# A change to a kernel

A Trainium2 kernel in raw Bass. Each change is traced through the code before it is run; then its result is given, and at the end why.

## The inputs

From the reference program:

~~~python
D_MODEL = 1024
BATCH = 1
SEQ = 1024
DEPTH = 1
DEC_BATCH = 8
DEC_SEQ = 1
PAST_LEN = 8192
PAGE_SIZE = 128
EPS = 1e-6
POOL_GROUPS = 4
POOL_IN = D_MODEL // 2
POOL_GC = POOL_IN // POOL_GROUPS
POOL_OUT_GC = D_MODEL // POOL_GROUPS
POOL_WINDOWS = (2, 4, 8, 16)
POOL_HIST = max(POOL_WINDOWS) - 1
RET_HEADS = 4
RET_DK = D_MODEL // 8
RET_DV = D_MODEL // RET_HEADS
RET_CHUNK = 128
ROPE_BASE = 10000.0
N_GROUPS = 4
EXPERTS_PER_GROUP = 8
N_EXPERTS = N_GROUPS * EXPERTS_PER_GROUP
TOP_K_EXPERT = 2
D_EXPERT = D_MODEL // 4
MOE_BLOCK = 128
QK_W = RET_HEADS * RET_DK
V_W = RET_HEADS * RET_DV
IN_SPLITS = (POOL_IN, POOL_IN + QK_W, POOL_IN + 2 * QK_W, POOL_IN + 2 * QK_W + V_W, POOL_IN + 2 * QK_W + V_W + D_MODEL)
IN_WIDTH = POOL_IN + 2 * QK_W + V_W + 2 * D_MODEL
kernel_name = 'hybrid_pool_retention_hmoe_step'
_drawn_inputs = setup_inputs
def setup_inputs(seed: int = 0) -> dict:
    key = jax.random.key(seed)
    ks = jax.random.split(key, 18)
    def nrm(k, shape, scale):
        return jax.random.normal(k, shape, jnp.float32) * scale
    return {
        'x_prompt': nrm(ks[0], (BATCH, SEQ, D_MODEL), 1.0),
        'x_sample': nrm(ks[1], (DEC_BATCH, DEC_SEQ, D_MODEL), 1.0),
        'state_pool': nrm(ks[2], (DEPTH, DEC_BATCH, POOL_HIST, POOL_IN), 1.0),
        'state_ret': nrm(ks[3], (DEPTH, DEC_BATCH, RET_HEADS, RET_DK, RET_DV), 0.5),
        'g_mix': 1.0 + nrm(ks[4], (DEPTH, D_MODEL), 0.05),
        'w_in': nrm(ks[5], (DEPTH, D_MODEL, IN_WIDTH), D_MODEL ** -0.5),
        'w_pool': nrm(ks[6], (DEPTH, POOL_GROUPS, POOL_GC, POOL_OUT_GC), POOL_GC ** -0.5),
        'pool_scale': 1.0 + nrm(ks[7], (DEPTH, D_MODEL), 0.1),
        'ret_gn': 1.0 + nrm(ks[8], (DEPTH, D_MODEL), 0.05),
        'w_out': nrm(ks[9], (DEPTH, D_MODEL, D_MODEL), D_MODEL ** -0.5),
        'g_ffn': 1.0 + nrm(ks[10], (DEPTH, D_MODEL), 0.05),
        'w_grp': nrm(ks[11], (DEPTH, D_MODEL, N_GROUPS), D_MODEL ** -0.5),
        'w_exp': nrm(ks[12], (DEPTH, D_MODEL, N_GROUPS, EXPERTS_PER_GROUP), D_MODEL ** -0.5),
        'w1': nrm(ks[13], (DEPTH, N_EXPERTS, D_MODEL, D_EXPERT), D_MODEL ** -0.5),
        'w3': nrm(ks[14], (DEPTH, N_EXPERTS, D_MODEL, D_EXPERT), D_MODEL ** -0.5),
        'w2': nrm(ks[15], (DEPTH, N_EXPERTS, D_EXPERT, D_MODEL), D_EXPERT ** -0.5),
        'g_final': 1.0 + nrm(ks[16], (D_MODEL,), 0.05),
    }
def setup_inputs(seed=0):
    import zlib
    import numpy as np
    out = dict(_drawn_inputs(seed))
    spreads = {}
    factors = {}
    for name, (base, spread) in spreads.items():
        noise = np.random.default_rng([zlib.crc32(name.encode()), seed]).standard_normal(out[name].shape)
        drawn = base * np.exp(spread * noise) if base else spread * noise
        out[name] = __import__('jax').numpy.asarray(drawn.astype(out[name].dtype))
    for name, factor in factors.items():
        out[name] = (out[name] * factor).astype(out[name].dtype)
    return out
~~~

## The kernel

This version passes the check below. Parts that the changes do not touch are left out, as marked.

~~~python
from contextlib import ExitStack
import numpy as np
import concourse.bass as bass
from concourse import mybir
F32 = mybir.dt.float32
F32R = mybir.dt.float32r
BF16 = mybir.dt.bfloat16
I32 = mybir.dt.int32
ALU = mybir.AluOpType
ACT = mybir.ActivationFunctionType
AX = mybir.AxisListType.X
P = 128
D = 1024
KT = D // P
SEQ, NB, NTOK = 1024, 8, 1032
NT = 9
CH = SEQ // P
TC = NTOK // 3
H = 4
DV = 256
# ... lines 21 to 25 left out
NE, EPG, FE = 32, 8, 256
SPILL = 16
NBLK = NE + SPILL
SLOTS = 3
# ... lines 30 to 32 left out
def shape_constants():
# ... lines 34 to 43 left out
    scale = P ** -0.5
# ... lines 45 to 81 left out
class Region:
    def __init__(self, nc, start, size):
        self.nc, self.at, self.end, self.where = nc, start, start + size, {}
    def place(self, name, shape, dtype):
        t = self.nc.alloc_sbuf_tensor_at(name, list(shape), dtype, offset=self.at)
        self.where[name] = self.at
        self.at += -(-int(np.prod(shape[1:])) * 4 // 32) * 32
        assert self.at <= self.end, (name, self.at - self.end)
        return t
class Steps:
    def __init__(self, eng, sem, carrier=None):
        self.eng, self.sem, self.carrier, self.base, self.n = eng, sem, carrier, 0, 0
    def do(self, ins):
        ins.then_inc(self.sem, 1)
        self.n += 1
        self.eng.wait_ge(self.sem, self.base + self.n)
        if self.carrier is not None:
            self.eng.sem_inc(self.carrier, 1)
# ... lines 100 to 121 left out
def step_kernel(nc, x_prompt, x_sample, state_pool, state_ret, g_mix, w_in, w_pool, pool_scale, ret_gn,
                w_out, g_ffn, w_grp, w_exp, w1, w3, w2, g_final, c_cs, c_hc, c_misc,
                y_prompt, y_sample, pool_p, ret_p, pool_s, ret_s):
    w_in = w_in[0].rearrange("(k p) n -> p k n", p=P)
    w_out = w_out[0].rearrange("(k p) n -> p k n", p=P)
    x_p = x_prompt[0]
# ... lines 128 to 134 stand in the diff
        banks = [ctx.enter_context(nc.psum_tensor(f"bank{i}", [P, 512], F32)) for i in range(8)]
        base = -(-nc.sbuf_base // 32) * 32
        size = (nc.sbuf_top - base) // 32 * 32
        ctx.enter_context(nc.sbuf_tensor("arena", [P, size // 4], F32))
        whole = Region(nc, base, size)
# ... lines 140 to 144 left out
        at_W = whole.at
# ... lines 146 to 183 left out
        x2 = rh.place("x2", [P, NT, D], F32)
# ... lines 185 to 191 left out
        rc = Region(nc, at_small, whole.end - at_small)
        xr = [rc.place(f"x_again{i}", [P, D], F32) for i in range(2)]
        h2 = [rc.place(f"h2_{i}", [P, D], F32) for i in range(2)]
        h2T = [rc.place(f"h2T{i}", [P, KT, P], F32) for i in range(2)]
# ... lines 196 to 209 stand in the diff
        pair_w = rc.place("pair_w", [P, NT, 2], F32)
# ... lines 211 to 218 stand in the diff
        rc.at += NT * NE * 2
        before_b = nc.alloc_sbuf_tensor_at("before_b", [P, NT + 1, NE], BF16, offset=rc.at)
        rc.at += (NT + 1) * NE * 2
        count_b = nc.alloc_sbuf_tensor_at("count_b", [P, 2, P], BF16, offset=rc.at)
        rc.at += 2 * P * 2
# ... lines 224 to 231 left out
        rs_ = Region(nc, rm.where[f"w13_{SLOTS - 1}"], 4 * 2 * KT * FE)
        ov_wide = rs_.place("ov_wide", [P, NE, 8], F32)
        ov_w = rs_.place("ov_w", [P, SPILL, NE], F32)
        ov_tmp = rs_.place("ov_tmp", [P, 2 * NT, NE], F32)
        ov_t8 = rs_.place("ov_t8", [P, 2 * NT, 8], F32)
# ... lines 237 to 244 stand in the diff
        w2_hi = rr.place("w2_hi", [P, 4, 512], F32R)
        rx = Region(nc, at_small, whole.end - at_small)
        xg = [rx.place(f"xg{i}", [P, D], F32) for i in range(SLOTS)]
        yb = [rx.place(f"y{i}", [P, D], F32) for i in range(2)]
        xT = [[rx.place(f"xT_{n}{i}", [P, KT, P], F32R) for n in ("hi", "lo")] for i in range(2)]
        aT = [[rx.place(f"aT_{n}{i}", [P, 2, P], F32R) for n in ("hi", "lo")] for i in range(2)]
        sig = [rx.place(f"sig{i}", [P, FE], F32) for i in range(2)]
# ... lines 252 to 259 stand in the diff
        HX, TX = 27, 36
        STAT, MEAN, VAR, GUESS, HALF, TMP, NOW, GCOL, EPSC, GFCOL = 48, 54, 55, 56, 57, 58, 60, 72, 80, 84
# ... lines 262 to 277 left out
        const_in = [sem("const_in_a"), sem("const_in_b")]
        rows_in = [sem(f"rows_in{t}") for t in range(NT)]
        raw_in = [sem(f"raw_in{i}") for i in range(3)]
        misc_in = sem("misc_in")
        gains_in = sem("gains_in")
        wvg_in = [sem(f"wvg_in{j}") for j in range(3)]
        ss_in = [sem(f"sample_state_in{i}") for i in range(2)]
        ss_out = [sem(f"sample_state_out{i}") for i in range(2)]
        st_out, u_out, fixed_out = sem("state_out"), sem("u_out"), sem("fixed_out")
        wo_in = [sem(f"w_out_in{k}") for k in range(3, KT)]
# ... lines 288 to 293 stand in the diff
        xg_in = [sem(f"xg_in{i}") for i in range(SLOTS)]
        part_out = [sem(f"part_out{i}") for i in range(SLOTS)]
        y_out = sem("y_out")
        mix_out = [sem(f"mixed_out{i}") for i in range(2)]
        by_pe = {n: sem(n) for n in (
# ... lines 299 to 302 left out
        by_act = {n: sem(n) for n in (
            "sq_done", "h_hi", "w_hi", "u_ev", "hist_ev", "ut_ev", "kz_ev", "v_ev", "sig_done",
            "m_hi", "sq2_done", "h2a_ev", "exp_done", "up_hi", "down_hi", "xT_hi_ev", "sig2_done", "aT_hi_ev",
            "y_ev", "sq3_done",
            "root_done", "root2_done", "root3_done")}
        by_dve = {n: sem(n) for n in (
# ... lines 309 to 318 stand in the diff
        steps_dve, steps_f, steps_front = sem("steps_dve"), sem("steps_f"), sem("steps_front")
        steps_c, steps_gate, steps_spill = sem("steps_c"), sem("steps_gate"), sem("steps_spill")
        carrier = {n: sem(f"carry_{n}") for n in ("pool", "sp", "dve")}
# ... lines 322 to 324 left out
        def after(n):
            return max(n, 0) + 1 if isinstance(n, int) else n + 1
        def carried(eng, who):
            eng.sem_inc(carrier[who], 1)
# ... lines 329 to 343 left out
        def is_first(t, n):
            return isinstance(t, int) and t < n
# ... lines 346 to 381 left out
        ROUND = 2 * SLOTS
# ... lines 383 to 391 left out
        def uses(s, g):
            return 2 * g + s // SLOTS + 1
        MAIN_USES = [len(range(s, NE, SLOTS)) for s in range(SLOTS)]
# ... lines 395 to 399 left out
        def spilled(eng, step, build=None):
            eng.wait_ge(S["spill_known"], after(1))
            many = eng.value_load(spill[0:1, 2 * SPILL:2 * SPILL + 1], min_val=0, max_val=SPILL)
            with eng.If(many > 0):
                if build is not None:
                    build()
                eng.wait_ge(S["spill_built"], after(1))
                with eng.Fori(0, SPILL) as i:
                    live = eng.value_load(spill[0:1, bass.ds(i, 1)], min_val=0, max_val=1)
                    with eng.If(live > 0):
                        step(NE + i, i)
                    eng.nop()
                eng.nop()
        ORDER = [CH] + list(range(CH))
        def rows_of(n):
# ... lines 415 to 424 stand in the diff
                sp.wait_ge(S["ct_mm"], after(2 * (t - 1)))
            sp.wait_ge(mix_out[s], 16 * ((5 - s) * (H - 1) + 1) + 16 * (t // 2))
            if t == CH:
                sp.dma_start(mi[s][0:NB, :], mixed_d[SEQ:NTOK, :]).then_inc(mi_in[s], 16)
            else:
                sp.dma_start(mi[s][:, :], mixed_d[t * P:(t + 1) * P, :]).then_inc(mi_in[s], 16)
        def load_x(sp, t):
# ... lines 432 to 434 left out
            if t == CH:
                sp.dma_start(xr[s][0:NB, :], x_s).then_inc(xr_in[s], 16)
# ... lines 437 to 450 left out
        def stage_c_sp(sp):
            sp.wait_ge(S["sum_done"], after(9 * H))
            sp.dma_start(gffn_b[:, :], g_ffn[0:1, :].to_broadcast([P, D])).then_inc(route_in, 16)
# ... lines 454 to 478 left out
            sp.dma_start(gfin_b[:, :], g_final.unsqueeze(0).to_broadcast([P, D])).then_inc(gains_in, 16)
# ... lines 480 to 482 left out
            def more(b, i):
                sp.wait_ge(S["down_used"], after(4 * b))
                carried(sp, "sp")
                e = sp.value_load(spill[0:1, bass.ds(i + SPILL, 1)], min_val=0, max_val=NE - 1)
                up_weights(sp, e, 0)
                down_weights(sp, e, 0)
            spilled(sp, more)
# ... lines 490 to 498 stand in the diff
                    sp.wait_ge(S["y_done"], after(n + 1 + half.start // 512))
                    sp.dma_start(dst[:, half], x2[rows_of(n), t, half]).then_inc(y_out, 16)
            sp.wait_ge(y_out, 16 * (NT + 1))
        def stage_c_act(act):
            act.wait_ge(S["v_mm"], after(9 * H))
            round_wout_rest(act, range(3, 4))
            def high(t):
                s = t % 2
                for b in range(2):
                    act.wait_ge(S["ct_mm"], after(2 * t + b + 1))
                    act.wait_ge(S["w_mm"], after(t - 1))
                    act.activation(mT[s][0][:, 4 * b:4 * b + 4, :].rearrange("p k n -> p (k n)"), banks[b][:, :],
                                   ACT.Copy).then_inc(S["m_hi"], 1)
# ... lines 512 to 533 left out
            def up_high(b, s, g, k):
                if k == 0:
                    act.wait_ge(w13_in[s % SLOTS], 32 * uses(s, g))
# ... lines 537 to 539 left out
                act.activation(hi, whole_w, ACT.Copy).then_inc(S["up_hi"], 1)
            def down_high(b, slot, used, j):
                if j == 0:
                    act.wait_ge(w2_in[slot], 16 * used)
                act.wait_ge(S["down_used"], after(4 * (b - 1) + j + 1))
                whole_w, hi, _ = down_piece(slot, j)
                act.activation(hi, whole_w, ACT.Copy).then_inc(S["down_hi"], 1)
            def x_high(b, s2):
                for n in range(2):
# ... lines 549 to 551 left out
                    act.activation(xT[s2][0][:, 4 * n:4 * n + 4, :].rearrange("p k n -> p (k n)"), banks[n][:, :],
                                   ACT.Copy).then_inc(S["xT_hi_ev"], 1)
            def sigmoid(b, s2):
                act.wait_ge(S["up_used"], after(KT * (b + 1)))
                act.wait_ge(S["a_done"], after(b - 1))
                act.activation(sig[s2][:, :], banks[2 + s2][:, 0:FE], ACT.Sigmoid).then_inc(S["sig2_done"], 1)
            def a_high(b, s2):
                act.wait_ge(S["at_mm"], after(b + 1))
                act.wait_ge(S["down_used"], after(4 * (b - 1)))
# ... lines 561 to 570 stand in the diff
            def step_m(b, s, g):
                last = isinstance(b, int) and b == NE - 1
                if not last:
# ... lines 574 to 597 left out
            def more(b, i):
                act.wait_ge(w13_in[0], 32 * (MAIN_USES[0] + i + 1))
                for k in range(KT):
                    act.wait_ge(S["up_used"], after(KT * (b - 1) + k + 1))
                    whole_w, hi, _ = up_piece(0, k)
                    act.activation(hi, whole_w, ACT.Copy).then_inc(S["up_hi"], 1)
# ... lines 604 to 608 left out
                for s in range(1, SLOTS):
                    act.wait_ge(part_out[s], 16 * MAIN_USES[s])
                act.wait_ge(part_out[0], 16 * (MAIN_USES[0] + i))
                y_out_of_psum(b, 0)
            spilled(act, more)
# ... lines 614 to 620 stand in the diff
                for a, b in NORM_GROUPS:
                    if b == n + 1:
                        act.wait_ge(S["sq3_done"], after(b))
# ... lines 624 to 628 left out
        def stage_c_pe(pe, last_samples):
            pe.wait_ge(S["sig_done"], after(9 * H))
            def mixed_over(t):
                s = t % 2
                for b in range(2):
# ... lines 634 to 636 left out
                    for j in range(4):
                        mm = pe.transpose(banks[b][:, j * P:(j + 1) * P], mi[s][:, (4 * b + j) * P:(4 * b + j + 1) * P],
                                          ident)
                    mm.then_inc(S["ct_mm"], 1)
            def out_product(t, ks):
# ... lines 642 to 645 left out
                for k in ks:
                    if t == 0:
                        pe.wait_ge(S["w_lo"], after(WOUT0 + (2 * k + 2 if k < 3 else 4 + k)))
                    for xi, wi in ((0, 0), (0, 1), (1, 0)):
                        for n in range(2):
                            mm = pe.matmul(banks[4 - 2 * s + n][:, :], mT[s][xi][:, k, :],
# ... lines 652 to 657 left out
            def x2_over(t, b):
# ... lines 659 to 664 left out
                for j in range(4):
                    k = 4 * b + j
                    mm = pe.transpose(out[:, j * P:(j + 1) * P], x2[:, t, k * P:(k + 1) * P], ident)
                mm.then_inc(S["t2_mm"], 1)
            def router(t):
# ... lines 670 to 675 left out
                for k in range(KT):
                    mm = pe.matmul(banks[7][:, at:at + 36], h2T[t % 2][:, k, :], wr[:, k, :], start=(k == 0),
                                   stop=(k == KT - 1))
                mm.then_inc(S["l_mm"], 1)
            def count(t):
# ... lines 681 to 683 left out
                mm = pe.matmul(banks[7][:, at:at + NE], count_b[:, 0, :], both_b[:, t, :], start=True, stop=(t == 0))
                if t > 0:
                    pe.wait_ge(S["before_done"], after(t))
                    mm = pe.matmul(banks[7][:, at:at + NE], count_b[:, 1, :], before_b[:, t, :], start=False, stop=True)
                mm.then_inc(S["count_mm"], 1)
            def listing(t):
                pe.wait_ge(S["hot_done"], after(t + 1))
                for j in range(2):
                    for a in range(2):
                        mm = pe.matmul(banks[2][:, 0:NE], slot_hot[:, t, j, :], planes[:, t, a, j, :],
# ... lines 694 to 731 left out
            pe.matmul(banks[7][:, TOTAL:TOTAL + NE], count_b[:, 1, :], before_b[:, NT, :], start=True, stop=True)\
                .then_inc(S["count_mm"], 1)
# ... lines 734 to 740 stand in the diff
                pe.wait_ge(xg_in[slot], 16 * used)
                view = xg[slot][:, :].rearrange("p (d k) -> p k d", k=KT)
                for n in range(2):
                    pe.wait_ge(S["xT_lo_ev"], after(2 * (b - 1) + n + 1))
                    for j in range(4):
                        mm = pe.transpose(banks[n][:, j * P:(j + 1) * P], view[:, 4 * n + j, :], ident)
                    mm.then_inc(S["xt2_mm"], 1)
            def up(b, slot, s2):
                pe.wait_ge(S["a_done"], after(b - 1))
                out = banks[2 + s2][:, :].rearrange("p (j f) -> p j f", j=2)
                for k in range(KT):
                    if k % 4 == 0:
                        pe.wait_ge(S["xT_lo_ev"], after(2 * b + k // 4 + 1))
                    pe.wait_ge(S["up_lo"], after(KT * b + k + 1))
                    _, hi, lo = up_piece(slot, k)
                    mm = three(pe, out, [t[:, k, :] for t in xT[s2]], [hi, lo], k == 0, k == KT - 1)
                    mm.then_inc(S["up_used"], 1)
            def a_over(b, s2):
                pe.wait_ge(S["a_done"], after(b + 1))
                pe.wait_ge(S["aT_lo_ev"], after(b))
                view = aa[s2][:, :].rearrange("p (f i) -> p i f", i=2)
                for i in range(2):
                    mm = pe.transpose(banks[4][:, i * P:(i + 1) * P], view[:, i, :], ident)
                mm.then_inc(S["at_mm"], 1)
            def down(b, slot, s2):
                pe.wait_ge(S["aT_lo_ev"], after(b + 1))
                pe.wait_ge(S["y_ev"], after(2 * b))
                for j in range(4):
                    pe.wait_ge(S["down_lo"], after(4 * b + j + 1))
                    _, hi, lo = down_piece(slot, j)
# ... lines 771 to 778 stand in the diff
                    down(b - 1, (s - 1) % SLOTS, (s - 1) % 2)
                a_over(b, s % 2)
# ... lines 781 to 797 left out
        def stage_c_dve(dve):
# ... lines 799 to 804 left out
            def along(v, n):
                return v.unsqueeze(2).to_broadcast([P, v.shape[1], n])
# ... lines 807 to 811 left out
            def norm(t):
# ... lines 813 to 899 left out
            dve.wait_ge(S["list_mm"], after(1))
            do(dve.tensor_scalar(idx_pair[:, 0:NE], banks[2][:, 0:NE], 4096.0, None, ALU.add))
            do(dve.tensor_scalar(idx_tok[:, 0:NE], idx_pair[:, 0:NE], 1, None, ALU.logical_shift_right))
            dve.sem_inc(S["routed"], 1)
# ... lines 904 to 908 left out
            def pair_weights():
                total, pg, e12 = vec[:, 2, :], vec[:, 7, :], vec[:, 6, :]
                dve.wait_ge(S["exp_done"], after(2))
                dve.tensor_reduce(pg, e4[:, :, :], AX, ALU.add)
                do(dve.tensor_scalar(total, e12, 1.0, None, ALU.add))
                dve.reciprocal(pg, pg)
# ... lines 915 to 920 stand in the diff
                dve.wait_ge(S["up_hi"], after(KT * b + k + 1))
                whole_w, hi, lo = up_piece(slot, k)
                dve.tensor_tensor(lo, whole_w, hi, ALU.subtract).then_inc(S["up_lo"], 1)
            def down_low(b, slot, j):
                dve.wait_ge(S["down_hi"], after(4 * b + j + 1))
                whole_w, hi, lo = down_piece(slot, j)
                dve.tensor_tensor(lo, whole_w, hi, ALU.subtract).then_inc(S["down_lo"], 1)
            def x_low(b, s2):
                for n in range(2):
                    dve.wait_ge(S["xT_hi_ev"], after(2 * b + n + 1))
                    hi, lo = (t[:, 4 * n:4 * n + 4, :].rearrange("p k n -> p (k n)") for t in xT[s2])
                    dve.tensor_tensor(lo, banks[n][:, :], hi, ALU.subtract).then_inc(S["xT_lo_ev"], 1)
            def gate(b, s2):
                steps_g.round_(start, b, 1)
                dve.wait_ge(S["sig2_done"], after(b + 1))
                dve.wait_ge(S["a_done"], after(b))
                steps_g.do(dve.tensor_tensor(act1[:, :], banks[2 + s2][:, 0:FE], sig[s2][:, :], ALU.mult))
                dve.wait_ge(S["at_mm"], after(b - 1))
                dve.tensor_tensor(aa[s2][:, :], banks[2 + s2][:, FE:2 * FE], act1[:, :], ALU.mult)\
                    .then_inc(S["a_done"], 1)
            def a_low(b, s2):
                dve.wait_ge(S["aT_hi_ev"], after(b + 1))
                hi, lo = (t[:, :, :].rearrange("p i n -> p (i n)") for t in aT[s2])
                dve.tensor_tensor(lo, banks[4][:, 0:2 * P], hi, ALU.subtract).then_inc(S["aT_lo_ev"], 1)
            def step_m(b, s, g):
                last = isinstance(b, int) and b == NE - 1
                if not last:
# ... lines 948 to 953 stand in the diff
                    x_low(b + 1, (s + 1) % 2)
# ... lines 955 to 964 stand in the diff
            dve.wait_ge(S["count_mm"], after(NT + 1))
            thr = misc[:, THR:THR + 8]
            st.do(dve.tensor_tensor(ov_wide[:, :, :], along(banks[7][:, TOTAL:TOTAL + NE], 8),
                                    thr.unsqueeze(1).to_broadcast([P, NE, 8]), ALU.is_gt))
            st.do(dve.tensor_reduce(ov_vec[:, 0, 0:1], ov_wide[:, :, :].rearrange("p e k -> p (e k)"), AX, ALU.add))
            dve.tensor_copy(spill[:, 2 * SPILL:2 * SPILL + 1], ov_vec[:, 0, 0:1]).then_inc(S["spill_known"], 1)
            def spill_list():
# ... lines 972 to 985 left out
                st.do(dve.tensor_tensor(blk, blk, q, ALU.add))
                st.do(dve.tensor_scalar(q, q, 1.0, None, ALU.min))
                st.do(dve.tensor_tensor(blk, blk, q, ALU.mult))
                hot = ov_planes[:, :, 0:SPILL]
                st.do(dve.tensor_tensor(hot, iota[:, 1:SPILL + 1].unsqueeze(1).to_broadcast([P, 2 * NT, SPILL]),
# ... lines 991 to 996 stand in the diff
                                        along(iota[:, 0:SPILL], NE), ALU.is_le))
                st.do(dve.tensor_reduce(ov, ov_w[:, :, :], AX, ALU.add) if NE == SPILL else
                      dve.tensor_reduce(ov[:, 0:SPILL], ov_w[:, :, :], AX, ALU.add))
                st.do(dve.tensor_scalar(spill[:, SPILL:2 * SPILL], ov[:, 0:SPILL], NE - 1.0, None, ALU.min))
# ... lines 1001 to 1006 stand in the diff
                st.do(dve.tensor_tensor(idx_pair[:, NE:NBLK], gap, pair, ALU.add))
                st.do(dve.tensor_scalar(idx_tok[:, NE:NBLK], idx_pair[:, NE:NBLK], 1, None, ALU.logical_shift_right))
                dve.sem_inc(S["spill_built"], 1)
            def more(b, i):
                for k in range(KT):
                    up_low(b, 0, k)
                x_low(b, 0)
                gate(b, 0)
                a_low(b, 0)
                for j in range(4):
# ... lines 1017 to 1029 stand in the diff
                    dve.scalar_tensor_tensor(out=x2[r, t, half], in0=x2[r, t, half], scalar=small[r, RS + n:RS + n + 1],
                                             in1=gfin_b[r, half], op0=ALU.mult, op1=ALU.mult)\
# ... lines 1032 to 1040 stand in the diff
                else:
                    scale_rows(n)
        def stage_c_pool(pool):
            for t in range(NT):
                s = t % 2
# ... lines 1046 to 1095 stand in the diff
            for s in range(SLOTS):
                pool.wait_ge(part_out[s], 16 * MAIN_USES[s])
            pool.sem_inc(S["parts_ready"], 1)
        @block.sync
        def _(sp):
            begin(sp, by_sp)
            def load_tile(t):
                sp.dma_start(xall[:, t, :], x_p[t * P:(t + 1) * P, :]).then_inc(rows_in[t], 16)
# ... lines 1104 to 1118 left out
            sp.dma_start(xall[0:P - NB, CH, :], x_p[LAST:SEQ, :]).then_inc(rows_in[CH], 16)
            sp.dma_start(xall[P - NB:P, CH, :], x_s).then_inc(rows_in[CH], 16)
# ... lines 1121 to 1124 left out
            for j in range(3):
                col = (1536, 2560, 3584)[j]
                sp.dma_start(wvg_raw[:, j, :, :], w_in[:, :, col:col + DV]).then_inc(wvg_in[j], 16)
            sp.dma_start(gn_b[:, :], ret_gn[0:1, :].to_broadcast([P, D])).then_inc(gains_in, 16)
# ... lines 1129 to 1214 left out
        def _(act):
# ... lines 1216 to 1223 left out
            def high_group(g, ks):
                at = group_cols(g)
                for k in ks:
                    act.wait_ge(S["xt_mm"], after(KT * g + k + 1))
                    act.activation(hT[0][:, k, at], turned(g, k)[:, 0:at.stop - at.start], ACT.Identity,
                                   scale=small[:, GCOL + k:GCOL + k + 1]).then_inc(S["h_hi"], 1)
# ... lines 1230 to 1261 left out
            def head(h, first, last):
# ... lines 1263 to 1293 left out
                for c in range(NT):
# ... lines 1295 to 1300 left out
                    act.activation(kz[c % 2][lo:P, :], banks[4][lo:P, 0:P], ACT.Copy if c == CH else ACT.Identity,
                                   scale=P ** -0.5 if c == CH else head_col(0)).then_inc(S["kz_ev"], 1)
# ... lines 1303 to 1324 left out
        def _(pe):
# ... lines 1326 to 1328 left out
            def h_over(g):
                for ks in (range(0, 6), range(6, KT)):
                    for t in range(3 * g, 3 * g + 3) if g < 2 else (CH, 6, 7):
# ... lines 1332 to 1334 left out
                        for k in ks:
                            pe.wait_ge(S["h_lo"], after(KT * g + k - 5))
                            mm = pe.transpose(turned(g, k)[:, at:at + P], xall[:, t, k * P:(k + 1) * P], ident)
                            if t % 3 == 2 if g < 2 else t == 7:
                                mm.then_inc(S["xt_mm"], 1)
            def attend_samples(h, n):
                def grow(g):
                    pe.wait_ge(S["s_upd"], after(4 * h + g - 1))
                    for i in range(2):
                        mm = pe.matmul(banks[2 + g % 2][:, i * DV:(i + 1) * DV], kblk[Q3:P, 2 * g + i, :],
                                       vb[0][Q3:P, :], start=True, stop=True)
                    mm.then_inc(S["skv_mm"], 1)
                def read(g):
                    pe.wait_ge(S["s_upd"], after(4 * h + g + 1))
                    for i in range(2):
                        b = 2 * g + i
                        mm = pe.matmul(banks[6][Q3:P, 0:DV], qm[:, b, :], sst[g % 2][:, i, :],
# ... lines 1352 to 1366 left out
            def first_products():
                for i, (j, tc) in enumerate(FIRST):
# ... lines 1369 to 1376 left out
                    for k in range(KT):
# ... lines 1378 to 1381 left out
                        mm = three(pe, out, [w[:, j, k, :] for w in wuqk],
# ... lines 1383 to 1388 left out
            def head(h, first):
                if first:
                    first_products()
                for n in range(9 if not first else 0):
# ... lines 1393 to 1403 left out
                    for k in range(KT):
                        mm = three(pe, out, [w[:, j, k, :] for w in wuqk],
# ... lines 1406 to 1704 left out
                    pool.tensor_tensor(mixed[s][:, :], onorm[:, :], pgate[:, :], ALU.add).then_inc(S["sum_done"], 1)
# ... lines 1706 to 1733 left out
        args.append(nc.dram_tensor(name, a.shape, _mybir.dt.from_np(a.dtype), kind="ExternalInput").ap())
# ... lines 1735 to 1739 left out
~~~

## The check

Each version is built for the chip and then run in the instruction-level simulator with its race detector on. The run must end, and the outputs must be finite and agree with the reference within bounds. A version can fail by a data race, a semaphore race, a deadlock, NaN or inf, wrong values, a read of memory that it has not written, or a refusal by the build. The simulator fills memory that was never written with NaN and refuses most reads of bytes that still belong to an earlier tile. The race detector takes semaphore waits and drains, with what follows from them, as order. Queue order serves between TensorE's matmuls and transposes, except in the row-tile case below; on another engine it does not order a compute instruction's write after an earlier compute instruction's read, whatever the distance. It also counts as data races, when nothing orders them, two engines on one PSUM bank and 32-partition quadrant, reads included; two matmuls from different row tiles of one tiling mode into one bank and quadrant; and two Pool instructions in which different Q7 cores both read or both write the same 16 partitions, the cores being counted from each operand's start partition. A wait on an engine's compute instruction covers its earlier compute instructions. Most reads of SBUF or PSUM bytes last written under another tensor's name are refused, padding included.

## Change 1, to the kernel above

~~~diff
--- before.py
+++ after.py
@@ -128,7 +128,7 @@
     x_s = x_sample.rearrange("b o d -> (b o) d")
     mixed_d = nc.dram_tensor("mixed_d", [NTOK, D], F32).ap()
     h2_d = nc.dram_tensor("h2_d", [NTOK, D], F32).ap()
-    part_d = nc.dram_tensor("part_d", [2 * NTOK, D], F32).ap()
+    sum_d = nc.dram_tensor("sum_d", [NTOK, D], F32).ap()
     with ExitStack() as ctx:
         def sem(name):
             return ctx.enter_context(nc.semaphore(name))
@@ -196,14 +196,14 @@
         junk_c = rc.place("junk_c", [P, D], F32)
         gffn_b = rc.place("gffn_b", [P, D], F32)
         wr = rc.place("w_router", [P, KT, 36], F32)
+        slot_hot = nc.alloc_sbuf_tensor_at("slot_hot", [P, NT, 2, P], BF16, offset=rc.at)
+        rc.at += NT * 2 * P * 2
         pick_s = rc.place("pick_scratch", [P, 48], F32)
         wide = rc.place("wide", [P, NE], F32)
         tmp_pos = rc.place("tmp_pos", [P, 2, NE], F32)
         gffn8 = rc.place("gffn8", [P, P], F32)
         planes = nc.alloc_sbuf_tensor_at("planes", [P, NT, 2, 2, NE], BF16, offset=rc.at)
         rc.at += NT * 2 * 2 * NE * 2
-        slot_hot = nc.alloc_sbuf_tensor_at("slot_hot", [P, NT, 2, P], BF16, offset=rc.at)
-        rc.at += NT * 2 * P * 2
         rc.at = max(rc.at, at_small + 4 * (3 * D + 2 * D + 4 * D + 4 * FE + 5 * FE))
         vec = rc.place("vec", [P, 8, NT], F32)
         e4 = rc.place("e4", [P, NT, 4], F32)
@@ -211,8 +211,12 @@
         idx_tok = rc.place("idx_tok", [P, NBLK], I32)
         idx_pair = rc.place("idx_pair", [P, NBLK], I32)
         spill = rc.place("spill", [P, 2 * SPILL + 1], I32)
-        icol = [rc.place(f"icol{i}", [P, 1], I32) for i in range(SLOTS)]
-        jcol = [rc.place(f"jcol{i}", [P, 1], I32) for i in range(SLOTS)]
+        icol = [rc.place(f"icol{i}", [P, 1], I32) for i in range(2 * SLOTS)]
+        slot_w = rc.place("slot_w", [P, NBLK], F32)
+        w_split = rc.place("w_split", [P, 2 * NT, 3], F32)
+        w_rest = rc.place("w_rest", [P, 2 * NT], F32)
+        w_bf = nc.alloc_sbuf_tensor_at("w_bf", [P, 2 * NT], BF16, offset=rc.at)
+        rc.at += -(-2 * NT * 2 // 32) * 32
         chosen = rc.place("chosen", [P, 2 * NT, NE], F32)
         pos = rc.place("pos", [P, 2 * NT], F32)
         both_b = nc.alloc_sbuf_tensor_at("both_b", [P, NT, NE], BF16, offset=rc.at)
@@ -237,8 +241,8 @@
         ov_vec = rs_.place("ov_vec", [P, 8, NBLK], F32)
         ov_hot = nc.alloc_sbuf_tensor_at("ov_hot", [P, 2 * NT, P], BF16, offset=rs_.at)
         rs_.at += 2 * NT * P * 2
-        ov_planes = nc.alloc_sbuf_tensor_at("ov_planes", [P, 2 * NT, 3 * SPILL], BF16, offset=rs_.at)
-        rs_.at += 2 * NT * 3 * SPILL * 2
+        ov_planes = nc.alloc_sbuf_tensor_at("ov_planes", [P, 2 * NT, 6 * SPILL], BF16, offset=rs_.at)
+        rs_.at += 2 * NT * 6 * SPILL * 2
         assert rs_.at <= rs_.end
         rr = Region(nc, at_rest, at_hT + 2 * KT * NTOK * 4 - at_rest)
         w13_hi = rr.place("w13_hi", [P, KT, 2, FE], F32R)
@@ -252,8 +256,7 @@
         act1 = rx.place("act1", [P, FE], F32)
         aa = [rx.place(f"a{i}", [P, FE], F32) for i in range(2)]
         assert rx.at <= rc.where["vec"], (rx.at, rc.where["vec"])
-        rf = Region(nc, at_W, 2 * 3 * KT * (P + DV) * 4)
-        parts = [rf.place(f"parts{i}", [P, 2, D], F32) for i in range(NT)]
+        w_planes = nc.alloc_sbuf_tensor_at("w_planes", [P, 2 * NT, 3, NE], BF16, offset=rx.where["y1"])
         gfin_b = rc.place("gfin_b", [P, D], F32)
         junk_f = rc.place("junk_f", [P, D], F32)
         SS, MS, RS = 0, 9, 18
@@ -288,6 +291,7 @@
         mi_in = [sem(f"mixed_in{i}") for i in range(2)]
         xr_in = [sem(f"x_again_in{i}") for i in range(2)]
         h2_out = [sem(f"h2_out{i}") for i in range(2)]
+        x2_out = sem("x2_out")
         route_in = sem("router_weights_in")
         w13_in = [sem(f"w13_in{i}") for i in range(SLOTS)]
         w2_in = [sem(f"w2_in{i}") for i in range(SLOTS)]
@@ -309,10 +313,10 @@
             "zeroed", "normed", "g_col", "now_ready", "h_lo", "w_lo", "qk_ev", "wp_ready", "pool_ready", "scm_done", "qx_done",
             "state_new", "rstd_done", "o_used", "on_ready", "pg_ready", "kblk_done", "qm_done", "s_upd",
             "m_lo", "x2_done", "h2_done", "h2b_ev", "wr_done", "exp_ready", "chosen_done", "before_done",
-            "hot_done", "routed", "spill_known", "spill_hot", "spill_built", "up_lo", "down_lo", "xT_lo_ev", "a_done", "aT_lo_ev", "x3_done",
+            "hot_done", "routed", "spill_known", "spill_hot", "spill_built", "up_lo", "down_lo", "xT_lo_ev", "a_done", "aT_lo_ev", "slot_w",
             "y_done")}
         by_pool = {n: sem(n) for n in (
-            "sgn_done", "sum_done", "icol_done", "jcol_done",
+            "sgn_done", "sum_done", "icol_done",
             "parts_ready")}
         by_sp = {n: sem(n) for n in ("head_stored",)}
         S = {**by_pe, **by_act, **by_dve, **by_pool, **by_sp}
@@ -415,10 +419,9 @@
             return slice(0, NB if ORDER[n] == CH else P)
         def halves_of(n):
             return (slice(0, D),) if n < NT - 1 else (slice(0, 512), slice(512, D))
-        NORM_GROUPS = ((0, 6), (6, 8), (8, 9))
-        TAIL = [("add", n) for n in range(7)] + [("norm", 0)] + [("scale", n) for n in range(3)] \
-            + [("add", 7), ("add", 8), ("norm", 1)] + [("scale", n) for n in (3, 4)] + [("norm", 2)] \
-            + [("scale", n) for n in range(5, 9)]
+        NORM_GROUPS = ((0, 2), (2, 5), (5, 9))
+        TAIL = [step for g, (a, b) in enumerate(NORM_GROUPS)
+                for step in [("norm", g)] + [("scale", n) for n in range(a, b)]]
         def load_mixed(sp, t):
             s = t % 2
             if t >= 2:
@@ -490,9 +493,7 @@
             sp.wait_ge(S["parts_ready"], after(1))
             for n, t in enumerate(ORDER):
                 r = rows_of(n)
-                sp.dma_start(parts[n][r, :, :].rearrange("p j n -> p (j n)"),
-                             part_d[2 * t * P:2 * (t * P + r.stop), :].rearrange("(p j) n -> p (j n)", j=2))\
-                    .then_inc(rows_in[n], 16)
+                sp.dma_start(x2[r, t, :], sum_d[t * P:t * P + r.stop, :]).then_inc(rows_in[n], 16)
             for n, t in enumerate(ORDER):
                 dst = y_prompt[0, t * P:(t + 1) * P, :] if t < CH else y_sample.rearrange("b o d -> (b o) d")
                 for half in halves_of(n):
@@ -561,10 +562,12 @@
                 act.activation(aT[s2][0][:, :, :].rearrange("p i n -> p (i n)"), banks[4][:, 0:2 * P], ACT.Copy)\
                     .then_inc(S["aT_hi_ev"], 1)
             def y_out_of_psum(b, s2):
+                if is_first(b, 1):
+                    act.wait_ge(S["slot_w"], after(1))
                 act.wait_ge(S["down_used"], after(4 * (b + 1)))
                 for n in range(2):
-                    act.activation(yb[s2][:, n * 512:(n + 1) * 512], banks[5 + n][:, :], ACT.Copy)\
-                        .then_inc(S["y_ev"], 1)
+                    act.activation(yb[s2][:, n * 512:(n + 1) * 512], banks[5 + n][:, :], ACT.Identity,
+                                   scale=slot_w[:, bass.ds(b, 1)]).then_inc(S["y_ev"], 1)
             def y_stored(b, s, g):
                 if not is_first(b, 2):
                     act.wait_ge(part_out[(s - 2) % SLOTS], 16 * uses(s - 2, g))
@@ -614,7 +617,7 @@
             act.activation(small[:, EPSC + 1:EPSC + 2], small[:, EPSC:EPSC + 1], ACT.Sqrt)
             for n in range(NT):
                 r = rows_of(n)
-                act.wait_ge(S["x3_done"], after(n + 1))
+                act.wait_ge(rows_in[n], 48 if n == CH else 32)
                 act.wait_ge(S["sq3_done"], after(n))
                 act.activation(junk_f[r, :], x2[r, ORDER[n], :], ACT.Square, scale=D ** -0.5,
                                accum_out=small[r, SS + n:SS + n + 1]).then_inc(S["sq3_done"], 1)
@@ -734,7 +737,7 @@
             def spill_list():
                 pe.wait_ge(S["spill_hot"], after(1))
                 for i in range(2 * NT):
-                    mm = pe.matmul(banks[0][:, 0:3 * SPILL], ov_hot[:, i, :], ov_planes[:, i, :], start=(i == 0),
+                    mm = pe.matmul(banks[0][:, 0:6 * SPILL], ov_hot[:, i, :], ov_planes[:, i, :], start=(i == 0),
                                    stop=(i == 2 * NT - 1))
                 mm.then_inc(S["spill_mm"], 1)
             def x_over(b, slot, used):
@@ -771,8 +774,17 @@
                     mm = three(pe, banks[5 + j // 2][:, :], [t[:, j % 2, :] for t in aT[s2]], [hi, lo], j % 2 == 0,
                                j % 2 == 1)
                     mm.then_inc(S["down_used"], 1)
+            def weight_list():
+                pe.wait_ge(S["hot_done"], after(NT + 1))
+                for i in range(2 * NT):
+                    mm = pe.matmul(banks[7][:, 0:3 * NE], slot_hot[:, i // 2, i % 2, :],
+                                   w_planes[:, i, :, :].rearrange("p a e -> p (a e)"), start=(i == 0),
+                                   stop=(i == 2 * NT - 1))
+                mm.then_inc(S["list_mm"], 1)
             def step_m(b, s, g):
                 up(b, s % SLOTS, s % 2)
+                if is_first(b, 1):
+                    weight_list()
                 if not (isinstance(b, int) and b == NE - 1):
                     x_over(b + 1, (s + 1) % SLOTS, uses(s + 1, g))
                 if not is_first(b, 1):
@@ -915,6 +927,23 @@
                 do(dve.reciprocal(total, total))
                 do(dve.tensor_tensor(pair_w[:, :, 0], pg, total, ALU.mult))
                 do(dve.tensor_tensor(pair_w[:, :, 1], pair_w[:, :, 0], e12, ALU.mult))
+            def weight_planes():
+                flat = pair_w[:, :, :].rearrange("p t j -> p (t j)")
+                high, mid, low = (w_split[:, :, i] for i in range(3))
+                b0 = w_bf[:, :]
+                do(dve.tensor_copy(b0, flat))
+                do(dve.tensor_copy(high, b0))
+                do(dve.tensor_tensor(w_rest[:, :], flat, high, ALU.subtract))
+                do(dve.tensor_copy(b0, w_rest[:, :]))
+                do(dve.tensor_copy(mid, b0))
+                do(dve.tensor_tensor(low, w_rest[:, :], mid, ALU.subtract))
+                dve.tensor_tensor(w_planes[:, :, :, :], chosen[:, :, :].unsqueeze(2).to_broadcast([P, 2 * NT, 3, NE]),
+                                  w_split[:, :, :].unsqueeze(3).to_broadcast([P, 2 * NT, 3, NE]), ALU.mult)\
+                    .then_inc(S["hot_done"], 1)
+            def slot_weights():
+                dve.wait_ge(S["list_mm"], after(2))
+                dve.tensor_reduce(slot_w[:, 0:NE], banks[7][:, 0:3 * NE].rearrange("p (a e) -> p e a", a=3), AX, ALU.add)\
+                    .then_inc(S["slot_w"], 1)
             steps_g = Steps(dve, steps_gate)
             start = 0
             def up_low(b, slot, k):
@@ -948,6 +977,8 @@
                     for k in range(6):
                         up_low(b + 1, (s + 1) % SLOTS, k)
                 gate(b, s % 2)
+                if is_first(b, 1):
+                    slot_weights()
                 if not last:
                     for k in range(6, KT):
                         up_low(b + 1, (s + 1) % SLOTS, k)
@@ -955,10 +986,13 @@
                 a_low(b, s % 2)
                 for j in range(4):
                     down_low(b, s % SLOTS, j)
-            for k in range(KT):
+            for k in range(4):
+                up_low(0, 0, k)
+            pair_weights()
+            weight_planes()
+            for k in range(4, KT):
                 up_low(0, 0, k)
             x_low(0, 0)
-            pair_weights()
             blocks(dve, step_m)
             st = Steps(dve, steps_spill)
             dve.wait_ge(S["down_used"], after(4 * (NE - 2)))
@@ -991,6 +1025,9 @@
                                         along(blk, SPILL), ALU.is_equal))
                 st.do(dve.tensor_tensor(ov_planes[:, :, SPILL:2 * SPILL], hot, along(misc[:, PAIR:PAIR + 2 * NT], SPILL),
                                         ALU.mult))
+                for i in range(3):
+                    st.do(dve.tensor_tensor(ov_planes[:, :, (3 + i) * SPILL:(4 + i) * SPILL], hot,
+                                            along(w_split[:, :, i], SPILL), ALU.mult))
                 dve.tensor_tensor(ov_planes[:, :, 2 * SPILL:3 * SPILL], hot, along(misc[:, TILE:TILE + 2 * NT], SPILL),
                                   ALU.mult).then_inc(S["spill_hot"], 1)
                 st.do(dve.tensor_tensor(ov_w[:, :, :], ovend.unsqueeze(1).to_broadcast([P, SPILL, NE]),
@@ -1001,6 +1038,8 @@
                 st.do(dve.tensor_scalar(spill[:, 0:SPILL], iota[:, 0:SPILL], ovend[:, NE - 1:NE], None, ALU.is_lt))
                 dve.wait_ge(S["spill_mm"], after(1))
                 gap, pair = ov_vec[:, 0, 0:SPILL], ov_vec[:, 7, 0:SPILL]
+                st.do(dve.tensor_reduce(slot_w[:, NE:NBLK], banks[0][:, 3 * SPILL:6 * SPILL]
+                                        .rearrange("p (a e) -> p e a", a=3), AX, ALU.add))
                 st.do(dve.tensor_scalar(gap, banks[0][:, 0:SPILL], -4096.0, 4096.0, ALU.mult, ALU.add))
                 st.do(dve.tensor_scalar(pair, banks[0][:, 2 * SPILL:3 * SPILL], 2.0 * P, None, ALU.mult))
                 st.do(dve.tensor_tensor(pair, pair, banks[0][:, SPILL:2 * SPILL], ALU.add))
@@ -1017,13 +1056,6 @@
                     down_low(b, 0, j)
             spilled(dve, more, spill_list)
             many = Steps(dve, steps_f)
-            def add_parts(n):
-                r, t = rows_of(n), ORDER[n]
-                dve.wait_ge(rows_in[n], 48 if n == CH else 32)
-                many.do(dve.scalar_tensor_tensor(out=x2[r, t, :], in0=parts[n][r, 0, :], scalar=pair_w[r, t, 0:1],
-                                                 in1=x2[r, t, :], op0=ALU.mult, op1=ALU.add))
-                dve.scalar_tensor_tensor(out=x2[r, t, :], in0=parts[n][r, 1, :], scalar=pair_w[r, t, 1:2],
-                                         in1=x2[r, t, :], op0=ALU.mult, op1=ALU.add).then_inc(S["x3_done"], 1)
             def scale_rows(n):
                 r, t = rows_of(n), ORDER[n]
                 for half in halves_of(n):
@@ -1032,9 +1064,7 @@
                         .then_inc(S["y_done"], 1)
             dve.wait_ge(gains_in, 32)
             for kind, n in TAIL:
-                if kind == "add":
-                    add_parts(n)
-                elif kind == "norm":
+                if kind == "norm":
                     a, b = NORM_GROUPS[n]
                     dve.wait_ge(S["root3_done"], after(n + 1))
                     many.do(rsqrt_columns(many, dve, *(small[:, at + a:at + b] for at in (SS, MS, HX, RS, TX))))
@@ -1046,50 +1076,53 @@
                 pool.wait_ge(S["h2_done"], after(t + 1))
                 if t == CH:
                     pool.dma_start(h2_d[SEQ:NTOK, :], h2[s][0:NB, :]).then_inc(h2_out[s], 16)
+                    pool.dma_start(sum_d[SEQ:NTOK, :], x2[0:NB, t, :]).then_inc(x2_out, 16)
                 else:
                     pool.dma_start(h2_d[t * P:(t + 1) * P, :], h2[s][:, :]).then_inc(h2_out[s], 16)
+                    pool.dma_start(sum_d[t * P:(t + 1) * P, :], x2[:, t, :]).then_inc(x2_out, 16)
             pool.wait_ge(h2_out[0], 16 * 5)
             pool.wait_ge(h2_out[1], 16 * 4)
             pool.wait_ge(S["x2_done"], after(2 * NT))
             pool.wait_ge(S["routed"], after(1))
-            def gather(b, slot, used):
+            def gather(b, slot, used, index):
                 if not is_first(b, SLOTS):
                     pool.wait_ge(xg_in[slot], 16 * (used - 1))
                     carried(pool, "pool")
                     pool.wait_ge(S["xt2_mm"], after(2 * (b - SLOTS + 1)))
                     carried(pool, "pool")
-                pool.tensor_copy(icol[slot][:, :], idx_tok[:, bass.ds(b, 1)]).then_inc(S["icol_done"], 1)
+                pool.tensor_copy(index[:, :], idx_tok[:, bass.ds(b, 1)]).then_inc(S["icol_done"], 1)
                 pool.wait_ge(S["icol_done"], after(b + 1))
                 carried(pool, "pool")
                 pool.indirect_dma_start(
                     out=xg[slot][:, :], out_offset=None, in_=h2_d,
-                    in_offset=bass.IndirectOffsetOnAxis(ap=icol[slot][:, :], axis=0),
+                    in_offset=bass.IndirectOffsetOnAxis(ap=index[:, :], axis=0),
                     bounds_check=NTOK - 1, oob_is_err=False).then_inc(xg_in[slot], 16)
-            def scatter(b, slot, used, s2):
-                if not is_first(b, SLOTS):
-                    pool.wait_ge(part_out[slot], 16 * (used - 1))
+            def scatter(b, slot, used_by_last, s2, index):
+                if is_first(b, 1):
+                    pool.wait_ge(x2_out, 16 * NT)
+                else:
+                    pool.wait_ge(part_out[(slot - 1) % SLOTS], 16 * used_by_last)
                     carried(pool, "pool")
-                pool.tensor_copy(jcol[slot][:, :], idx_pair[:, bass.ds(b, 1)]).then_inc(S["jcol_done"], 1)
-                pool.wait_ge(S["jcol_done"], after(b + 1))
-                carried(pool, "pool")
                 pool.wait_ge(S["y_ev"], after(2 * b + 2))
                 carried(pool, "pool")
                 pool.indirect_dma_start(
-                    out=part_d, out_offset=bass.IndirectOffsetOnAxis(ap=jcol[slot][:, :], axis=0),
+                    out=sum_d, out_offset=bass.IndirectOffsetOnAxis(ap=index[:, :], axis=0),
                     in_=yb[s2][:, :], in_offset=None,
-                    bounds_check=2 * NTOK - 1, oob_is_err=False).then_inc(part_out[slot], 16)
+                    bounds_check=NTOK - 1, oob_is_err=False, compute_op=ALU.add).then_inc(part_out[slot], 16)
             def step_m(b, s, g):
-                gather(b, s % SLOTS, uses(s, g))
+                gather(b, s % SLOTS, uses(s, g), icol[s])
                 if not is_first(b, SLOTS):
-                    scatter(b - SLOTS, s % SLOTS, uses(s - SLOTS, g), (s - SLOTS) % 2)
+                    scatter(b - SLOTS, s % SLOTS, uses(s - SLOTS - 1, g), (s - SLOTS) % 2, icol[(s - SLOTS) % ROUND])
             blocks(pool, step_m)
             for b in range(NE - SLOTS, NE):
-                scatter(b, b % SLOTS, MAIN_USES[b % SLOTS], b % 2)
+                scatter(b, b % SLOTS, (b - 1) // SLOTS + 1, b % 2, icol[b % ROUND])
             def more(b, i):
                 pool.wait_ge(S["xt2_mm"], after(2 * b))
                 carried(pool, "pool")
-                gather(b, 0, MAIN_USES[0] + i + 1)
-                scatter(b, 0, MAIN_USES[0] + i + 1, 0)
+                for s in range(SLOTS):
+                    pool.wait_ge(part_out[s], 16 * MAIN_USES[s])
+                gather(b, 0, MAIN_USES[0] + i + 1, icol[0])
+                scatter(b, 0, MAIN_USES[SLOTS - 1], 0, icol[0])
                 pool.wait_ge(part_out[0], 16 * (MAIN_USES[0] + i + 1))
                 carried(pool, "pool")
             spilled(pool, more)
~~~

### Trace

1. The diff, in order.
 - `part_d` becomes `sum_d [1032, D]`.
 - `slot_hot` moves ahead of `pick_s`.
 - `jcol` goes, `icol` has six columns, and `slot_w`, `w_split`, `w_rest`, `w_bf` are new.
 - `ov_planes` doubles to 96 columns. `parts` goes, and `w_planes` sits on `y1`.
 - `x2_out` and `slot_w` are new semaphores; `x3_done` and `jcol_done` go.
 - `NORM_GROUPS` and `TAIL` are regrouped, and SP reloads `x2` from `sum_d`.
 - ACT scales y by `slot_w[:, ds(b,1)]` and waits on `rows_in`.
 - PE gets `weight_list` into bank 7, and `spill_list` is 96 wide.
 - DVE gets `weight_planes` and `slot_weights`, and `pair_weights` moves earlier. Three spill planes and a reduce are added; `add_parts` goes.
 - Pool stores x2, then scatters with add in a chain.

2. Where does `slot_hot` lie now? Offsets from `at_small` in rc: xr to 8192, h2 to 16384, h2T to 24576, junk_c 28672, gffn_b 32768, wr 33920. So `slot_hot` is 33920..38528. In rx: xg to 12288, y0 to 16384, y1 to 20480, xT0 hi/lo to 28672, xT1 hi to 32768, xT1 lo to 36864, aT0 hi to 37888, aT0 lo to 38912, the last aT to 40960, sig to 43008. It overlaps xT1 lo and aT0. Are these written before `weight_list` reads? `x_low(1)` needs `xT_hi_ev`, hence `xt2_mm` of block 1, and PE issues `x_over(1)` after `weight_list`. aT0 needs `at_mm` from `a_over(0)`, later still. sig0, needed right after `up(0)`, starts at 40960 and is clear.

3. `w_planes` takes 18*3*32*2 = 3456 bytes of the 4096 at 16384, where h2T0 was. h2T0's readers are the router matmuls; routing on DVE follows from their logits. ACT first writes y1 for block 1 after `down_used` 8, and those PE products follow `weight_list`; `S["slot_w"]` also puts ACT after the DVE write. y1 is then written whole. No conflict.

4. Other space: spill region 4*2*8*256 = 16384. Adding 1024 + 2048 + 2304 + 576 + 1536 + 4608 + 3456 gives 15552, which fits. Persistent growth in rc is about 0.5 KiB; the total cannot be formed.

5. Counts: `hot_done` gets NT increments from the tiles, as `listing` waits `after(t + 1)`, and one more from `weight_planes`; PE waits `after(NT + 1)`. `list_mm` goes 1, then 2; DVE waits `after(2)`. Could DVE waiting `exp_done` after four `up_low` deadlock? ACT's `up_high` for block 0 asks only `w13_in`. PE's `x_over(0)` needs the gather, which needs `routed`, already given. Nothing in print needs a later DVE step. ACT's exact place for the exponentials is left out.

6. Bank 7: `weight_list` writes columns 0..95 with start on the first matmul. That clears bits, not data, over the bank, as the Trainium skill's PSUM page states. No group is open there, and every prior DVE read precedes `hot_done`. `TOTAL` is read after the loop; its column is in a left-out line, so whether it lies above 95 is not visible. `slot_weights` reads after `list_mm`, and PE does not return to bank 7.

7. Values: bf16 splits of 8+8+8 bits carry fp32 exactly. DVE steps use `do`, which waits on each result, b0's rewrite included. The product has three free dimensions on `chosen`, within the three-pattern tensor_tensor form. Do the pad rows of tile CH bring NaN times zero? `add_parts` read `pair_w` only on rows r before. The printed transposes take `x2[:, t, ...]` over all 128 partitions. A NaN pad row would be carried on through them already, so x2 there is finite and the softmax with it. Pad rows must have `chosen` zero, since counts use `both_b` over all partitions. The pair order of `chosen` matches `(t j)` if `slot_hot[:, i // 2, i % 2]` does; the writing lines are left out.

8. Scatter chain. b=3 issues scatter 0, which waits `x2_out` 144 = nine stores, the full count. b=4: scatter 1 waits part_out[0] >= 16. g=1, s=0: scatter 3 waits part_out[2] at uses(-4,1) = 2-2+1 = 1; block 2 is that slot's first. g=1, s=3: scatter 6 waits part_out[2] at uses(-1,1) = 2; block 5 is its second. Tail: 29 waits part_out[1] 28//3+1 = 10, 30 waits part_out[2] 10, 31 waits part_out[0] 11. All match. Thus each add begins only after the previous add's full count, as the Trainium skill's DMA page asks for accumulating DMAs. Within one scatter, an expert's tokens are distinct, and empty slots hold 4096>>1 = 2048 > 1031, dropped.

9. `icol` reuse: gather(b) rewrites `icol[b % 6]`, last read by scatter(b-6), issued at step b-3. Scatter(b-5) at step b-2 waited for its completion. Gather(b-6) was covered by the `xg_in` wait of gather(b-3). The spill path waits all three `part_out` at MAIN_USES 11, 11, 10 before touching icol[0], and part_out[0] again at the end of each trip. The block-0 branch needs an int b at step 3; `blocks` is left out, but the int-only `is_first(b, SLOTS)` suggests an unrolled first round.

10. yb and y scale: ACT's `part_out` wait for b-2 stays. `slot_w[:, 0:NE]` is guarded by `S["slot_w"]`, and the spill columns by `spill_built`, after `st.do` of the reduce. Is a register-offset pointer legal as an activation scale? Pool's tensor_copy and the weights use register slices; for a scale pointer the Trainium skill does not say. This remains the open legality question.

11. Tail: SP overwrites x2 after `parts_ready`, and Pool had waited `x2_out`, `h2_done`, `x2_done` and `routed`, covering all x2 readers. `rows_in` reaches 32, and 48 for n=8, whose semaphore had two initial loads. With `add_parts` gone, DVE loses its `rows_in` wait. ACT waits it, then `sq3_done`, then gives `root3_done`, on which every norm group waits before its scaling. Groups 0-2, 2-5, 5-9 cover all nine once, and root3_done counts 1, 2, 3 match. `y_done` order is 0..8 as SP expects.

12. Spill planes: columns 48..95 hold the three splits, written before `spill_hot` on DVE with waits; the reduce over a=3 reads exactly them after `spill_mm`.

13. Forecast: no fault follows from the printed lines. The riskiest access is the accumulating scatter into `sum_d`, closed by `pool.wait_ge(part_out[(slot - 1) % SLOTS], 16 * used_by_last)` with `x2_out` for the first. What remains is the unseen `TOTAL` column and the dynamic scale pointer. The version should pass.

Verdict before the run: it passes the check (chance of passing: 75 in 100).

### Result

The version passed the check. It also gave the right result on a Trainium2 chip.

## Why change 1 passed

A near version read memory that it had not written, or went out of bounds:

~~~text
RuntimeError: Attempt to read data for sbuf tensor slot_hot_141 (id: 99) accessed memory that's potentially conflicting with
  - sig0_197 (line 86, 
~~~

From that version to this one:

~~~diff
--- before.py
+++ after.py
@@ -197,4 +197,6 @@
         gffn_b = rc.place("gffn_b", [P, D], F32)
         wr = rc.place("w_router", [P, KT, 36], F32)
+        slot_hot = nc.alloc_sbuf_tensor_at("slot_hot", [P, NT, 2, P], BF16, offset=rc.at)
+        rc.at += NT * 2 * P * 2
         pick_s = rc.place("pick_scratch", [P, 48], F32)
         wide = rc.place("wide", [P, NE], F32)
@@ -203,6 +205,4 @@
         planes = nc.alloc_sbuf_tensor_at("planes", [P, NT, 2, 2, NE], BF16, offset=rc.at)
         rc.at += NT * 2 * 2 * NE * 2
-        slot_hot = nc.alloc_sbuf_tensor_at("slot_hot", [P, NT, 2, P], BF16, offset=rc.at)
-        rc.at += NT * 2 * P * 2
         rc.at = max(rc.at, at_small + 4 * (3 * D + 2 * D + 4 * D + 4 * FE + 5 * FE))
         vec = rc.place("vec", [P, 8, NT], F32)
~~~

The weak place is the late read of `slot_hot`. `weight_list` is issued after `up(0)`, when the block buffers laid over the routing scratch are already coming into use.

Offsets from `at_small`: `wr` ends at 33920, so `slot_hot` takes 33920..38528. Over it lie `xT` lo of block 1 (32768..36864) and both `aT` buffers of block 0 (36864..38912). Their writers depend on `x_over(1)` and `a_over(0)`, which PE issues after `weight_list`. `sig[0]` is different: `sigmoid(0)` waits `S["up_used"]` for `up(0)`, and its other printed wait, on `a_done`, concerns no block before 0. ACT may therefore write it before or during `weight_list`. It starts at 40960, above `slot_hot`.

In the near version `pick_s`, `wide`, `tmp_pos`, `gffn8` and `planes` came first (192 + 128 + 256 + 512 + 2304 bytes), so `slot_hot` took 37312..41920 and shared 40960..41920 with `sig[0]`. The message names that pair, `slot_hot` read and `sig0` conflicting. After the move `planes` shares those bytes instead, but `listing` has finished with it before `routed`, on which block 0's gather depends.

The rule, that most reads of bytes reused under another tensor's name are refused under the old one, comes from the check and the message. The overlap itself comes from the code.

The trace in hindsight. The forecast was right. Step 2 decided it: it placed `slot_hot` at 33920..38528, listed the buffers above it, and noted that sig0 "starts at 40960 and is clear", exactly the pair that broke the near version. The recount gives the same offsets. Step 5 on ACT's exponentials, step 6 on the `TOTAL` column, step 7 on the `chosen` pad rows and pair order, and step 9 on `blocks` rested on left-out lines. The pass and the right result on the chip settle step 10's doubt: the activation scale pointer at a register offset, `slot_w[:, bass.ds(b, 1)]`, builds and works there. They do not settle `TOTAL`, whose column stays unprinted.

To carry over. When a new, later instruction reads a scratch tensor that shares bytes with another phase's buffers, sum both layouts in bytes and check, for each overlapping buffer, that its first write depends on that read's completion or, for a compute read, on that of a later compute instruction of the same engine.
